# Prologue rework: first RMSNorm pipelined per 128-token tile, parameter-row loads split over two queues, input transposes reordered

A Trainium2 kernel in raw Bass, reviewed for correctness before it was run.

## The reference

~~~python
import jax, jax.numpy as jnp
from jax import lax
import numpy as np
D_MODEL = 1024
BATCH = 1
SEQ = 512
DEPTH = 1
W_A = 512
A_GROUPS = 8
A_CONV = 3
W_B = 1024
LRU_HEADS = 8
LRU_HEAD_DIM = W_B // LRU_HEADS
B_CONV = 4
LRU_C = 8.0
W_C = 512
POOL_WINDOWS = (2, 4, 8, 16)
POOL_GROUPS = len(POOL_WINDOWS)
POOL_GROUP_DIM = W_C // POOL_GROUPS
N_BRANCH = 3
SPLITS = [W_A, 2 * W_A, 3 * W_A, 3 * W_A + W_B, 3 * W_A + 2 * W_B,
          3 * W_A + 2 * W_B + W_C, 3 * W_A + 2 * W_B + W_C + D_MODEL,
          3 * W_A + 2 * W_B + W_C + 2 * D_MODEL]
IN_COLS = 3 * W_A + 2 * W_B + W_C + N_BRANCH * D_MODEL
N_GROUPS = 4
EXPERTS_PER_GROUP = 4
N_EXPERTS = N_GROUPS * EXPERTS_PER_GROUP
TOP_K = 2
D_EXPERT = 512
EPS = 1e-6
kernel_name = "hybrid_conv_lru_pool_hmoe"
def rmsnorm(x, g):
    xf = x.astype(jnp.float32)
    y = xf * lax.rsqrt(jnp.mean(xf * xf, axis=-1, keepdims=True) + EPS)
    return (y * g.astype(jnp.float32)).astype(x.dtype)
def causal_dwconv(x, w):
    k, c = w.shape
    return lax.conv_general_dilated(
        x, w[:, None, :].astype(x.dtype), window_strides=(1,), padding=[(k - 1, 0)],
        dimension_numbers=("NWC", "WIO", "NWC"), feature_group_count=c)
def rg_lru(x, w_a, b_a, w_x, b_x, lam):
    bsz, s, w = x.shape
    xh = x.reshape(bsz, s, LRU_HEADS, LRU_HEAD_DIM)
    r = jax.nn.sigmoid(jnp.einsum("bshi,hij->bshj", xh, w_a) + b_a).reshape(bsz, s, w)
    i = jax.nn.sigmoid(jnp.einsum("bshi,hij->bshj", xh, w_x) + b_x).reshape(bsz, s, w)
    log_a = -LRU_C * r.astype(jnp.float32) * jax.nn.softplus(-lam.astype(jnp.float32))
    a = jnp.exp(log_a)
    b = jnp.sqrt(-jnp.expm1(2.0 * log_a)) * (i * x).astype(jnp.float32)
    def combine(left, right):
        a_l, b_l = left
        a_r, b_r = right
        return a_r * a_l, a_r * b_l + b_r
    _, h = lax.associative_scan(combine, (a, b), axis=1)
    return h.astype(x.dtype)
def multiscale_pool(u):
    s = u.shape[1]
    cs = jnp.cumsum(u.astype(jnp.float32), axis=1)
    t = jnp.arange(1, s + 1, dtype=jnp.float32)
    outs = []
    for g, w in enumerate(POOL_WINDOWS):
        c = cs[..., g * POOL_GROUP_DIM:(g + 1) * POOL_GROUP_DIM]
        lag = jnp.pad(c, ((0, 0), (w, 0), (0, 0)))[:, :s]
        cnt = jnp.minimum(t, float(w))[None, :, None]
        outs.append((c - lag) / cnt)
    pooled = jnp.concatenate(outs, axis=-1)
    return (pooled - u.astype(jnp.float32)).astype(u.dtype)
def mixer_sublayer(h, w_in, conv_a_w, w_a_out, conv_b_w, conv_b_b, lru_wa, lru_ba,
                   lru_wx, lru_bx, lru_lambda, w_b_out, pool_w, pool_scale, w_c_out, w_o):
    bsz, s, _ = h.shape
    z = h @ w_in
    a_b, a_c, a_x, b_x, b_y, c_u, g_a, g_b, g_c = jnp.split(z, SPLITS, axis=-1)
    y_a = a_b * causal_dwconv(a_c * a_x, conv_a_w)
    xb = causal_dwconv(b_x, conv_b_w) + conv_b_b
    y_b = rg_lru(xb, lru_wa, lru_ba, lru_wx, lru_bx, lru_lambda) * jax.nn.gelu(b_y)
    pc = multiscale_pool(c_u).reshape(bsz, s, POOL_GROUPS, POOL_GROUP_DIM)
    y_c = jnp.einsum("bsgi,gij->bsgj", pc, pool_w).reshape(bsz, s, W_C) * pool_scale
    m = (jax.nn.sigmoid(g_a) * (y_a @ w_a_out)
         + jax.nn.sigmoid(g_b) * (y_b @ w_b_out)
         + jax.nn.sigmoid(g_c) * (y_c @ w_c_out))
    return m @ w_o
def hier_moe(h, w_grp, b_grp, w_exp, b_exp, w1, w3, w2):
    bsz, s, d = h.shape
    t = h.reshape(-1, d)
    n_tok = t.shape[0]
    grp_prob = jax.nn.softmax((t @ w_grp + b_grp).astype(jnp.float32), axis=-1)
    g_p, g_idx = lax.top_k(grp_prob, 1)
    exp_logits = (t @ w_exp + b_exp).astype(jnp.float32).reshape(n_tok, N_GROUPS, EXPERTS_PER_GROUP)
    sel = jnp.take_along_axis(exp_logits, g_idx[:, :, None], axis=1)[:, 0]
    e_val, e_idx = lax.top_k(sel, TOP_K)
    e_w = jax.nn.softmax(e_val, axis=-1) * g_p
    within = jnp.sum(jax.nn.one_hot(e_idx, EXPERTS_PER_GROUP, dtype=jnp.float32) * e_w[..., None], axis=1)
    gate = (jax.nn.one_hot(g_idx[:, 0], N_GROUPS, dtype=jnp.float32)[:, :, None]
            * within[:, None, :]).reshape(n_tok, N_EXPERTS).astype(h.dtype)
    out = jnp.zeros_like(t)
    for e in range(N_EXPERTS):
        hid = jax.nn.silu(t @ w1[e]) * (t @ w3[e])
        out = out + gate[:, e:e + 1] * (hid @ w2[e])
    return out.reshape(bsz, s, d)
def setup_inputs(seed: int = 0) -> dict:
    key = jax.random.key(seed)
    ks = jax.random.split(key, 32)
    def nrm(k, shape, scale):
        return jax.random.normal(k, shape, jnp.float32) * scale
    L, D = DEPTH, D_MODEL
    u = jax.random.uniform(ks[12], (L, W_B), jnp.float32, minval=0.9, maxval=0.999)
    sig = u ** (1.0 / LRU_C)
    lam = jnp.log(sig) - jnp.log1p(-sig)
    return {
        "x": nrm(ks[0], (BATCH, SEQ, D), 1.0),
        "norm1_g": 1.0 + nrm(ks[1], (L, D), 0.02),
        "w_in": nrm(ks[2], (L, D, IN_COLS), D ** -0.5),
        "conv_a_w": nrm(ks[3], (L, A_CONV, W_A), A_CONV ** -0.5),
        "w_a_out": nrm(ks[4], (L, W_A, D), W_A ** -0.5),
        "conv_b_w": nrm(ks[5], (L, B_CONV, W_B), B_CONV ** -0.5),
        "conv_b_b": nrm(ks[6], (L, W_B), 0.01),
        "lru_wa": nrm(ks[7], (L, LRU_HEADS, LRU_HEAD_DIM, LRU_HEAD_DIM), LRU_HEAD_DIM ** -0.5),
        "lru_ba": nrm(ks[8], (L, LRU_HEADS, LRU_HEAD_DIM), 0.01),
        "lru_wx": nrm(ks[9], (L, LRU_HEADS, LRU_HEAD_DIM, LRU_HEAD_DIM), LRU_HEAD_DIM ** -0.5),
        "lru_bx": nrm(ks[10], (L, LRU_HEADS, LRU_HEAD_DIM), 0.01),
        "lru_lambda": lam,
        "w_b_out": nrm(ks[11], (L, W_B, D), W_B ** -0.5),
        "pool_w": nrm(ks[13], (L, POOL_GROUPS, POOL_GROUP_DIM, POOL_GROUP_DIM), POOL_GROUP_DIM ** -0.5),
        "pool_scale": 1.0 + nrm(ks[14], (L, W_C), 0.02),
        "w_c_out": nrm(ks[15], (L, W_C, D), W_C ** -0.5),
        "w_o": nrm(ks[16], (L, D, D), D ** -0.5),
        "norm2_g": 1.0 + nrm(ks[17], (L, D), 0.02),
        "router_grp_w": nrm(ks[18], (L, D, N_GROUPS), D ** -0.5),
        "router_grp_b": nrm(ks[19], (L, N_GROUPS), 0.01),
        "router_exp_w": nrm(ks[20], (L, D, N_EXPERTS), D ** -0.5),
        "router_exp_b": nrm(ks[21], (L, N_EXPERTS), 0.01),
        "moe_w1": nrm(ks[22], (L, N_EXPERTS, D, D_EXPERT), D ** -0.5),
        "moe_w3": nrm(ks[23], (L, N_EXPERTS, D, D_EXPERT), D ** -0.5),
        "moe_w2": nrm(ks[24], (L, N_EXPERTS, D_EXPERT, D), D_EXPERT ** -0.5),
        "final_g": 1.0 + nrm(ks[25], (D,), 0.02),
    }
def reference(x, norm1_g, w_in, conv_a_w, w_a_out, conv_b_w, conv_b_b, lru_wa, lru_ba,
              lru_wx, lru_bx, lru_lambda, w_b_out, pool_w, pool_scale, w_c_out, w_o,
              norm2_g, router_grp_w, router_grp_b, router_exp_w, router_exp_b,
              moe_w1, moe_w3, moe_w2, final_g):
    for l in range(DEPTH):
        h = rmsnorm(x, norm1_g[l])
        x = x + mixer_sublayer(h, w_in[l], conv_a_w[l], w_a_out[l], conv_b_w[l], conv_b_b[l],
                               lru_wa[l], lru_ba[l], lru_wx[l], lru_bx[l], lru_lambda[l],
                               w_b_out[l], pool_w[l], pool_scale[l], w_c_out[l], w_o[l])
        h = rmsnorm(x, norm2_g[l])
        x = x + hier_moe(h, router_grp_w[l], router_grp_b[l], router_exp_w[l], router_exp_b[l],
                         moe_w1[l], moe_w3[l], moe_w2[l])
    return rmsnorm(x, final_g)
_drawn_inputs = setup_inputs
def setup_inputs(seed=0):
    import zlib
    import numpy as np
    out = dict(_drawn_inputs(seed))
    spreads = {}
    factors = {'lru_ba': 64.0,
     'lru_bx': 64.0,
     'pool_scale': 10.815,
     'router_grp_b': 19.173,
     'router_exp_b': 35.441,
     'final_g': 7.87,
     'conv_b_b': 4.33,
     'norm2_g': 3.691}
    for name, (base, spread) in spreads.items():
        noise = np.random.default_rng([zlib.crc32(name.encode()), seed]).standard_normal(out[name].shape)
        drawn = base * np.exp(spread * noise) if base else spread * noise
        out[name] = __import__('jax').numpy.asarray(drawn.astype(out[name].dtype))
    for name, factor in factors.items():
        out[name] = (out[name] * factor).astype(out[name].dtype)
    return out
~~~

## The kernel before

This version passed the check below.

Parts that the change does not touch are left out, as marked.

~~~python
from contextlib import ExitStack
import concourse.bass as bass
from concourse import mybir
P = 128
SEQ, D = 512, 1024
TT = SEQ // P
KD = D // P
NE, NG, EPG = 16, 4, 4
DE = 512
N = 512
RAW_SLOTS = 6
SUB_SLOTS = 4
EXTRAS = 7
SLOTS = (NE + EXTRAS) * P
WINDOWS = (2, 4, 8, 16)
BIG = 1.0e30
EPS = 1e-6
F32, F32R = mybir.dt.float32, mybir.dt.float32r
F16, I32, U32 = mybir.dt.float16, mybir.dt.int32, mybir.dt.uint32
ALU = mybir.AluOpType
ACT = mybir.ActivationFunctionType
AX_X = mybir.AxisListType.X
MUL, ADD, SUB = ALU.mult, ALU.add, ALU.subtract
JOBS = [
# ... lines 25 to 31 left out
NJ = len(JOBS)
TITLES = []
# ... lines 34 to 36 left out
JOB = {t: i for i, t in enumerate(TITLES)}
SUBS, CHUNK_OF_JOB = [], []
# ... lines 39 to 44 left out
MIX_CHUNKS, MIX_SUBS = _c, len(SUBS)
SUBS_BEFORE = [sum(1 for s in SUBS if s[0] < j) for j in range(NJ + 1)]
assert MIX_SUBS == SUBS_BEFORE[NJ]
ROWS = {}
# ... lines 49 to 53 left out
NROWS = _r
def trunk(nc, x, norm1_g, w_in, conv_a_w, w_a_out, conv_b_w, conv_b_b, lru_wa, lru_ba, lru_wx,
# ... lines 56 to 65 left out
    h2_dram = nc.dram_tensor("h2_rows", (SEQ, D), F32, kind="Internal").ap()
    y_dram = nc.dram_tensor("expert_rows", (SLOTS, D), F32, kind="Internal").ap()
    y_blocks = y_dram.rearrange("(b p) d -> b p d", p=P)
    with ExitStack() as ctx:
        def sb(name, shape, dt=F32):
            return ctx.enter_context(nc.sbuf_tensor(name, shape, dt))
        def sem(name):
            return ctx.enter_context(nc.semaphore(name))
        ps = ctx.enter_context(nc.psum_tensor("ps", [P, 8, N], F32))
# ... lines 75 to 132 left out
        def s(name):
            if name not in named:
                named[name] = sem(name)
            return named[name]
        reader = {"a_c": "act", "a_x": "dve", "a_b": "dve", "c_u": "act", "gate": "act", "pool": "both",
                  "a_out": "dve", "c_out": "dve", "b_out": "dve", "lru_r0": "act", "lru_i0": "act",
                  "lru_r1": "act", "lru_i1": "act", "b_x0": "both", "b_x1": "both", "b_y0": "act",
                  "b_y1": "act", "w_o": "dve"}
        def act_reads(j):
            return sum(reader[k] in ("act", "both") for k, _, _ in JOBS[:j + 1])
        def dve_reads(j):
            return sum(reader[k] in ("dve", "both") for k, _, _ in JOBS[:j + 1])
        def gate_of(g):
            return tb if g == 5 else sg
        def bank(j, q):
            return 4 * (j % 2) + q
        def col(name, i):
            r = ROWS[name] + i
            return cols[:, r:r + 1]
        def mix_sub(i):
            j, c, half, _ = SUBS[i]
            t = raw[:, c % RAW_SLOTS, 2 * half:2 * half + 2, :]
            if JOBS[j][0] == "pool":
                return raw[:, c % RAW_SLOTS, 0:1, :], 1
            return t, 2
        block = ctx.enter_context(nc.Block())
        def body_base(e):
            return (MIX_CHUNKS, MIX_SUBS, 0) if isinstance(e, int) and e == 0 else (MIX_CHUNKS + 4, MIX_SUBS + 8, e - 1)
        XTRA_BASE = (MIX_CHUNKS + 6 * NE, MIX_SUBS + 12 * NE)
        @block.sync
        def _(sp):
            def load(c0, turn, dst, src, subs_before):
                slot = c0 % RAW_SLOTS
                if subs_before is not None:
                    sp.wait_ge(lo_made, subs_before)
                sp.dma_start(dst, src).then_inc(raw_in[slot], 16)
            def chunk_end(c):
                if c < MIX_CHUNKS:
                    return sum(1 for q in SUBS if q[1] <= c)
                return MIX_SUBS + 2 * (c - MIX_CHUNKS + 1)
            for t in range(TT):
                sp.dma_start(m_rows[:, t, :], x_rows[t]).then_inc(s(f"x_in{t}"), 16)
            for j, (kind, arg, n) in enumerate(JOBS):
                for i in range((n + 1) // 2):
                    c = CHUNK_OF_JOB[j] + i
                    slot = c % RAW_SLOTS
                    free = chunk_end(c - RAW_SLOTS) if c >= RAW_SLOTS else None
                    dst = raw[:, slot, :, :]
                    if kind in ("lru_r0", "lru_r1"):
# ... lines 182 to 201 left out
                    load(c, 0, dst, src, free)
            def expert_chunk(c0, turn, src):
                load(c0, turn, raw[:, c0 % RAW_SLOTS, :, :], src,
                     12 * turn + chunk_end(c0 - RAW_SLOTS))
            for i, w in enumerate((w1_c, w1_c, w3_c, w3_c)):
                expert_chunk(MIX_CHUNKS + i, 0, w[0, i % 2])
            def body(e, last=False):
# ... lines 209 to 213 left out
                for i in range(2):
                    expert_chunk(c0 + (i if last else 4 + i), turn, w2_c[e - 1, i])
            with sp.Fori(1, NE) as e:
                body(e)
            body(NE, last=True)
            sp.wait_ge(s("extras_known"), 1)
            n_extra = sp.value_load(xtra_i[0:1, 8:9], min_val=0, max_val=EXTRAS)
            with sp.If(n_extra > 0):
                with sp.Fori(0, EXTRAS) as j:
                    with sp.If(n_extra > j):
                        e = sp.value_load(xtra_i[0:1, bass.ds(j, 1)], min_val=0, max_val=NE - 1)
                        c0 = XTRA_BASE[0]
                        for i, w in enumerate((w1_c, w1_c, w3_c, w3_c, w2_c, w2_c)):
                            expert_chunk(c0 + i, j, w[e, i % 2])
            for t in range(TT):
                sp.wait_ge(s("final_rows"), t + 1)
                sp.dma_start(out_rows[t], y_got[t][0]).then_inc(s(f"stored{t}"), 16)
            for t in range(TT):
                sp.wait_ge(s(f"stored{t}"), 16)
        @block.gpsimd
        def _(pool):
            nc.gpsimd.memset(ident[:, :], 0.0).then_inc(s("pool_step"), 1)
            pool.wait_ge(s("pool_step"), 1)
            nc.gpsimd.affine_select(out=ident[:, :], in_=ident[:, :], compare_op=ALU.not_equal, fill=1.0, base=0,
                                    pattern=[[-1, P]], channel_multiplier=1).then_inc(s("ident_made"), 1)
            pool.dma_start(w_r[:, :, 0:NG], router_grp_w[0].rearrange("(k p) g -> p k g", p=P)).then_inc(s("router_in"), 16)
            pool.dma_start(w_r[:, :, NG:20], router_exp_w[0].rearrange("(k p) g -> p k g", p=P)).then_inc(s("router_in"), 16)
            pool.dma_start(b_r[:, 0:NG], router_grp_b.partition_broadcast(P)).then_inc(s("router_in"), 16)
            pool.dma_start(b_r[:, NG:20], router_exp_b.partition_broadcast(P)).then_inc(s("router_in"), 16)
            nc.gpsimd.iota(slot_iota[:, :], pattern=[[1, P]], base=0, channel_multiplier=0,
                           allow_small_or_imprecise_dtypes=True).then_inc(s("iotas"), 1)
            nc.gpsimd.iota(tok_id[:, :], pattern=[[P, TT]], base=0, channel_multiplier=1,
                           allow_small_or_imprecise_dtypes=True).then_inc(s("iotas"), 1)
            nc.gpsimd.iota(rc[:, 0, :, :], pattern=[[0, TT], [1, NE]], base=-32, channel_multiplier=0,
                           allow_small_or_imprecise_dtypes=True).then_inc(s("iotas"), 1)
            nc.gpsimd.iota(rc[:, 1, :, :].rearrange("p t (g e) -> p t g e", e=EPG), pattern=[[0, TT], [1, NG], [0, EPG]],
                           base=-8, channel_multiplier=0, allow_small_or_imprecise_dtypes=True).then_inc(s("iotas"), 1)
            nc.gpsimd.iota(rc[:, 2, :, 0:NG], pattern=[[0, TT], [1, NG]], base=-8, channel_multiplier=0,
                           allow_small_or_imprecise_dtypes=True).then_inc(s("iotas"), 1)
            nc.gpsimd.iota(rc[:, 3, :, :], pattern=[[0, TT], [P, NE]], base=0, channel_multiplier=0,
                           allow_small_or_imprecise_dtypes=True).then_inc(s("iotas"), 1)
            nc.gpsimd.iota(cnt[:, 0, :], pattern=[[-P, NE]], base=(NE - 1) * P, channel_multiplier=0,
                           allow_small_or_imprecise_dtypes=True).then_inc(s("iotas"), 1)
            nc.gpsimd.iota(xtra[:, :, :], pattern=[[1, 8], [0, NE]], base=0, channel_multiplier=0,
                           allow_small_or_imprecise_dtypes=True).then_inc(s("iotas"), 1)
            nc.gpsimd.iota(inv_cnt[:, :, :], pattern=[[0, 4], [1, 16]], base=1, channel_multiplier=0,
                           allow_small_or_imprecise_dtypes=True).then_inc(s("iotas"), 1)
            nc.gpsimd.memset(eps_col[:, :], EPS).then_inc(s("eps_made"), 1)
            nc.gpsimd.memset(ones16[:, :], 1.0).then_inc(s("pool_step"), 1)
            pool.wait_ge(s("pool_step"), 2)
            nc.gpsimd.affine_select(out=ltri[:, :], in_=ones16[:, :], compare_op=ALU.is_gt, fill=0.0, base=0,
                                    pattern=[[1, P]], channel_multiplier=-1).then_inc(s("iotas"), 1)
            flat_x = x.rearrange("b t d -> (b t) d")
            pool.wait_ge(s("y_a"), 4)
            for at in range(NE * P, SLOTS, SEQ):
                n_rows = min(SEQ, SLOTS - at)
                pool.dma_start(y_dram[at:at + n_rows, :], flat_x[0:n_rows, :]).then_inc(s(f"filled{at}"), 16)
            for at in range(NE * P, SLOTS, SEQ):
                pool.wait_ge(s(f"filled{at}"), 16)
            pool.wait_ge(s("gated"), 24)
            pool.dma_start(norm2_row, norm2_g.partition_broadcast(P)).then_inc(s("norm_rows"), 16)
            pool.dma_start(final_row, final_g.rearrange("(l d) -> l d", l=1).partition_broadcast(P)).then_inc(s("norm_rows"), 16)
            pool.wait_ge(s("m_split"), 2)
            pool.dma_start(m_rows, x_rows.rearrange("t p d -> p t d")).then_inc(s("x_again"), 16)
            for t in range(TT):
                pool.wait_ge(s("h2"), t + 1)
# ... lines 280 to 282 left out
            def carry_waits(n):
                if not (isinstance(n, int) and n == 0):
                    pool.wait_ge(s("ticks"), n)
                nc.gpsimd.tensor_tensor(tick[:, :], ones16[:, 0:1], ones16[:, 0:1], MUL).then_inc(s("ticks"), 1)
            def gather(b, tick_no, first=False):
                pool.wait_ge(s("idx_made"), b + 1)
# ... lines 289 to 291 left out
                nc.gpsimd.indirect_dma_start(out=sel, out_offset=None, in_=h2_dram[:, :],
                                             in_offset=bass.IndirectOffsetOnAxis(ap=idx[:, 0:1], axis=0)
                                             ).then_inc(s("sel_in"), 16)
            def store(b, tick_no, rows_of=None):
                pool.wait_ge(s("y_act"), b + 1)
                pool.wait_ge(s("y_dve"), b + 1)
                carry_waits(tick_no)
                pool.dma_start(y_blocks[b], y_out if rows_of is None else rows_of).then_inc(s("y_stored"), 16)
            gather(0, 0, first=True)
            gather(1, 1)
# ... lines 302 to 323 left out
        def _(act):
            made = [0]
            def hi_sub(dst_slot, src, cols_n):
                nc.scalar.activation(w_hi[:, dst_slot, 0:cols_n, :], src, ACT.Copy).then_inc(hi_made, 1)
            def split_next():
                i = made[0]
# ... lines 330 to 334 left out
                    act.wait_ge(sub_used, i - SUB_SLOTS + 1)
                t, n = mix_sub(i)
                hi_sub(i % SUB_SLOTS, t, n)
                made[0] += 1
            def split_to(j):
                while made[0] < SUBS_BEFORE[min(j + 1, NJ)]:
                    split_next()
            def more(j):
                if made[0] < SUBS_BEFORE[min(j + 3, NJ)]:
                    split_next()
            def moe_hi(i0, turn, c0, k):
                c = c0 + k // 2
                act.wait_ge(raw_in[c % RAW_SLOTS], 16 * (turn + c // RAW_SLOTS + 1))
                act.wait_ge(sub_used, 12 * turn + (i0 + k - SUB_SLOTS + 1))
                hi_sub((i0 + k) % SUB_SLOTS, raw[:, c % RAW_SLOTS, 2 * (k % 2):2 * (k % 2) + 2, :], 2)
            for name, w, k in (("norm1_g", norm1_g, 8), ("conv_a_w", conv_a_w, 12), ("conv_b_w", conv_b_w, 32),
                               ("conv_b_b", conv_b_b, 8), ("lru_ba", lru_ba, 8), ("lru_bx", lru_bx, 8),
                               ("lru_lambda", lru_lambda, 8), ("pool_scale", pool_scale, 4)):
                src = w if len(w.shape) == 2 else w.rearrange("l a c -> l (a c)")
                act.dma_start(rows[ROWS[name]:ROWS[name] + k, :],
                               src.rearrange("l (r c) -> (l r) c", c=P)).then_inc(s("rows_in"), 16)
            for t in (0, 2):
                act.wait_ge(s(f"x_in{t}"), 16)
                nc.scalar.activation(flat["ta"][:, t // 2 * D:(t // 2 + 1) * D], m_rows[:, t, :],
                                     ACT.Square, accum_out=stat[:, 0, t:t + 1]).then_inc(s("sq1"), 1)
            act.wait_ge(s("ms1"), 1)
            nc.scalar.activation(stat[:, 2, :], stat[:, 1, :], ACT.Sqrt).then_inc(s("root1"), 1)
            act.wait_ge(s("rstd1"), 1)
            for t in (1, 3):
                nc.scalar.activation(m_rows[:, t, :], m_rows[:, t, :], ACT.Copy, scale=stat[:, 3, t:t + 1]).then_inc(s(f"x_scaled{t}"), 1)
            split_next()
            split_next()
            for k in range(KD):
                if k == 4 or k == 6:
                    split_next()
                act.wait_ge(s("x_turned"), k + 1)
                nc.scalar.activation(h_hi[:, k, :], ps[:, k, :], ACT.Identity, scale=col("norm1_g", k)).then_inc(s("h_hi"), 1)
            act.wait_ge(s("cols_made"), 1)
            lam = cols[:, ROWS["lru_lambda"]:ROWS["lru_lambda"] + KD]
            nc.scalar.activation(c8[:, 0, :], lam, ACT.Abs).then_inc(s("abs_lam"), 1)
            act.wait_ge(s("abs_lam"), 1)
            nc.scalar.activation(c8[:, 1, :], c8[:, 0, :], ACT.Exp, scale=-1.0).then_inc(s("exp_lam"), 1)
            def wait_job(j):
                act.wait_ge(job_done, j + 1)
            def hi_of(src, name_in, name_out, y0, src_wait=None):
                for q in range(4):
                    act.wait_ge(s(name_in), q + 1)
                    nc.scalar.activation(y_hi[:, y0 + q, :], src[:, q, :], ACT.Copy).then_inc(s(name_out), 1)
            for j, (kind, arg, n) in enumerate(JOBS):
                title = TITLES[j]
                split_to(j + 1)
                if kind == "a_c":
                    wait_job(j)
                    for q in range(4):
                        ins = nc.scalar.activation(tb[:, q, :], ps[:, bank(j, q), :], ACT.Copy).then_inc(s("a_c"), 1)
                    act.wait_ge(s("a_c"), 4)
                    act.sem_inc(act_read, 1)
                elif kind == "a_b":
                    hi_of(ta, "y_a", "y_a_hi", 0)
                elif kind == "c_u":
                    wait_job(j)
                    act.wait_ge(s("a_u"), 4)
                    for q in range(4):
                        nc.scalar.activation(tb[:, q, :], ps[:, bank(j, q), :], ACT.Copy).then_inc(s("c_u"), 1)
                    act.wait_ge(s("c_u"), 4)
                    act.sem_inc(act_read, 1)
# ... lines 401 to 412 left out
                elif kind == "pool":
                    wait_job(j)
                    for q in range(4):
                        nc.scalar.activation(y_hi[:, 4 + q, :], ps[:, bank(j, q), :], ACT.Identity,
                                             scale=col("pool_scale", q)).then_inc(s("y_c_hi"), 1)
                    act.wait_ge(s("y_c_hi"), 4)
                    act.sem_inc(act_read, 1)
                elif kind in ("b_x0", "b_x1"):
# ... lines 421 to 426 left out
                    for q in range(4):
                        c = 4 * g + q
                        nc.scalar.activation(ta[:, q, :], ps[:, bank(j, q), :], ACT.Identity,
                                             scale=col("conv_b_w", 3 * KD + c), bias=col("conv_b_b", c)).then_inc(s(f"x_b{g}_tap"), 1)
                    act.wait_ge(s(f"x_b{g}_tap"), 4)
                    act.sem_inc(act_read, 1)
                    hi_of(ta, f"x_b{g}", f"x_b{g}_hi", 4 * g)
                elif kind in ("lru_r0", "lru_r1"):
# ... lines 435 to 439 left out
                    for q in range(4):
                        nc.scalar.activation(tb[:, q, :], ps[:, bank(j, q), :], ACT.Sigmoid,
                                             bias=col("lru_ba", 4 * g + q)).then_inc(s(f"r{g}"), 1)
                    act.wait_ge(s(f"r{g}"), 4)
                    act.sem_inc(act_read, 1)
                elif kind in ("lru_i0", "lru_i1"):
                    g = arg
                    wait_job(j)
                    for q in range(4):
                        nc.scalar.activation(tc[:, q, :], ps[:, bank(j, q), :], ACT.Sigmoid,
                                             bias=col("lru_bx", 4 * g + q)).then_inc(s(f"i{g}"), 1)
                    act.wait_ge(s(f"i{g}"), 4)
                    act.sem_inc(act_read, 1)
# ... lines 453 to 458 left out
                    for q in range(4):
                        nc.scalar.activation(td[:, q, :], tb[:, q, :], ACT.Tanh,
                                             scale=c8[:, 8, 4 * g + q:4 * g + q + 1]).then_inc(s(f"t{g}"), 1)
                    more(j)
                    for q in range(4):
                        act.wait_ge(s(f"t{g}"), q + 1)
                        nc.scalar.activation(tb[:, q, :], tb[:, q, :], ACT.Exp,
                                             scale=c8[:, 9, 4 * g + q:4 * g + q + 1]).then_inc(s(f"a{g}"), 1)
                    more(j)
                    for q in range(4):
                        act.wait_ge(s(f"ratio{g}"), q + 1)
                        nc.scalar.activation(td[:, q, :], td[:, q, :], ACT.Sqrt, scale=2.0).then_inc(s(f"root_b{g}"), 1)
                elif kind in ("b_y0", "b_y1"):
                    g = arg // N - 5
                    wait_job(j)
                    act.wait_ge(s(f"ratio{g}"), 4)
                    for q in range(4):
                        nc.scalar.activation(ta[:, q, :], ps[:, bank(j, q), :], ACT.Gelu_apprx_tanh).then_inc(s(f"gelu{g}"), 1)
                    act.wait_ge(s(f"gelu{g}"), 4)
                    act.sem_inc(act_read, 1)
                    more(j)
                    hi_of(td, f"y_b{g}_prod", f"y_b{g}_hi", 4 * g)
                elif kind == "b_out":
                    act.wait_ge(job_done, JOB["gate5"] + 1)
                    for q in range(4):
                        act.wait_ge(s("m_sum"), 4 * arg + q + 1)
                        nc.scalar.activation(h_hi[:, 4 * arg + q, :], mt[:, 4 * arg + q, :], ACT.Copy).then_inc(s("m_hi"), 1)
            def root_of(t):
                act.wait_ge(s("x_mid"), t + 1)
                if t:
                    act.wait_ge(s("sq2"), t)
                nc.scalar.activation(flat["ta"][:, 0:D], m_rows[:, t, :], ACT.Square,
                                     accum_out=stat[:, 0, t:t + 1]).then_inc(s("sq2"), 1)
                act.wait_ge(s("ms2"), t + 1)
                nc.scalar.activation(stat[:, 2, t:t + 1], stat[:, 1, t:t + 1], ACT.Sqrt).then_inc(s("root2"), 1)
            def copy_h2_t(t):
                act.wait_ge(s("h2_turned"), t + 1)
# ... lines 496 to 498 left out
                nc.scalar.activation(h2_t[t % 2].rearrange("p k s -> p (k s)"),
                                     ps[:, b0:b0 + 2, :].rearrange("p a b -> p (a b)"), ACT.Copy).then_inc(s("h2_t"), 1)
            c0, i0 = MIX_CHUNKS, MIX_SUBS
            root_of(0)
# ... lines 503 to 516 left out
            def sel_hi(b):
                act.wait_ge(s("sel_turned"), b + 1)
                nc.scalar.activation(h_hi[:, :, 0:P], ps[:, 4:6, :].rearrange("p a (k s) -> p (a k) s", s=P),
                                     ACT.Copy).then_inc(s("sel_hi"), 1)
            def silu_of(b, first=False):
                act.wait_ge(s("h1"), b + 1)
# ... lines 523 to 525 left out
            def hid_hi(b):
                act.wait_ge(s("hid_turned"), b + 1)
                nc.scalar.activation(h_hi[:, 0:4, P:2 * P], ps[:, 6, :].rearrange("p (k s) -> p k s", s=P),
                                     ACT.Copy).then_inc(s("hid_hi"), 1)
            def y_half(b, first=False, last=False):
                act.wait_ge(s("y"), b + 1)
                if not first and not last:
                    act.wait_ge(s("y_stored"), 16 * b)
                nc.scalar.activation((y_last if last else y_out)[:, 0:N], ps[:, 2, :], ACT.Copy).then_inc(s("y_act"), 1)
            sel_hi(0)
            for k in range(4, 8):
# ... lines 537 to 561 left out
            act.wait_ge(s("extras_known"), 1)
            n_extra = act.value_load(xtra_i[0:1, 8:9], min_val=0, max_val=EXTRAS)
            with act.If(n_extra > 0):
                with act.Fori(0, EXTRAS) as j:
                    with act.If(n_extra > j):
                        b = NE + j
                        cx, ix = XTRA_BASE
                        sel_hi(b)
                        for k in range(8):
                            moe_hi(ix, j, cx, k)
                        silu_of(b)
                        for k in range(8, 12):
                            moe_hi(ix, j, cx, k)
                        hid_hi(b)
                        y_half(b)
            act.wait_ge(s("eps_made"), 1)
            nc.scalar.activation(stat[:, 5, 0:1], eps_col[:, :], ACT.Sqrt).then_inc(s("table_in"), 1)
            for t in range(TT):
                act.wait_ge(s("merged"), t + 1)
                if t:
                    act.wait_ge(s("sq3"), t)
                nc.scalar.activation(flat["tb"][:, 0:D], m_rows[:, t, :], ACT.Square,
                                     accum_out=stat[:, 4, t:t + 1]).then_inc(s("sq3"), 1)
                act.wait_ge(s("sq3"), t + 1)
                nc.scalar.activation(stat[:, 6, t:t + 1], stat[:, 4, t:t + 1], ACT.Sqrt, scale=1.0 / D,
                                     bias=eps_col[:, :]).then_inc(s("root3"), 1)
        @block.vector
        def _(dve):
            made = [0]
            steps = [0]
            V = nc.vector
            def link(ins):
                steps[0] += 1
                ins.then_inc(s("dve_step"), 1)
                dve.wait_ge(s("dve_step"), steps[0])
            def lo_sub(slot, src, n):
                V.tensor_tensor(w_lo[:, slot, 0:n, :], src, w_hi[:, slot, 0:n, :], SUB).then_inc(lo_made, 1)
            def split_next():
                i = made[0]
                dve.wait_ge(hi_made, i + 1)
                t, n = mix_sub(i)
                lo_sub(i % SUB_SLOTS, t, n)
                made[0] += 1
            def split_to(j):
                while made[0] < SUBS_BEFORE[min(j + 1, NJ)]:
                    split_next()
            def more(j):
                if made[0] < SUBS_BEFORE[min(j + 3, NJ)]:
                    split_next()
            def moe_lo(i0, turn, c0, k):
                dve.wait_ge(hi_made, 12 * turn + (i0 + k + 1))
                c = c0 + k // 2
                lo_sub((i0 + k) % SUB_SLOTS, raw[:, c % RAW_SLOTS, 2 * (k % 2):2 * (k % 2) + 2, :], 2)
            for t in (1, 3):
                dve.wait_ge(s(f"x_in{t}"), 16)
                V.tensor_tensor_reduce(out=flat["tb"][:, t // 2 * D:(t // 2 + 1) * D], in0=m_rows[:, t, :], in1=m_rows[:, t, :],
                                       scale=1.0, scalar=0.0, op0=MUL, op1=ADD,
                                       accum_out=stat[:, 0, t:t + 1]).then_inc(s("sq1"), 1)
            dve.wait_ge(s("sq1"), TT)
            V.tensor_scalar(stat[:, 1, :], stat[:, 0, :], 1.0 / D, EPS, MUL, ADD).then_inc(s("ms1"), 1)
            dve.wait_ge(s("root1"), 1)
            V.reciprocal(stat[:, 3, :], stat[:, 2, :]).then_inc(s("rstd1"), 1)
            dve.wait_ge(s("rstd1"), 1)
            for t in (0, 2):
                V.tensor_scalar(m_rows[:, t, :], m_rows[:, t, :], stat[:, 3, t:t + 1], None, MUL).then_inc(s(f"x_scaled{t}"), 1)
            dve.wait_ge(s("rows_turned"), 1)
            V.tensor_copy(cols[:, :], ps[:, 7, 0:NROWS]).then_inc(s("cols_made"), 1)
            split_next()
            split_next()
            for k in range(KD):
                if k == 4 or k == 6:
                    split_next()
                dve.wait_ge(s("h_hi"), k + 1)
                V.scalar_tensor_tensor(out=h_lo[:, k, :], in0=ps[:, k, :], scalar=col("norm1_g", k),
                                       in1=h_hi[:, k, :], op0=MUL, op1=SUB).then_inc(s("h_lo"), 1)
            dve.wait_ge(s("iotas"), 10)
            for g, w in enumerate(WINDOWS):
                link(V.tensor_scalar(inv_cnt[:, g, :], inv_cnt[:, g, :], float(w), None, ALU.min))
            link(V.reciprocal(inv_cnt[:, :, :], inv_cnt[:, :, :]))
            dve.wait_ge(s("exp_lam"), 1)
            lam = cols[:, ROWS["lru_lambda"]:ROWS["lru_lambda"] + KD]
            e_, z, z2, q_ = c8[:, 1, :], c8[:, 2, :], c8[:, 3, :], c8[:, 4, :]
            link(V.tensor_scalar(z, e_, 2.0, None, ADD))
            link(V.reciprocal(z, z))
            link(V.tensor_tensor(z, z, e_, MUL))
            link(V.tensor_tensor(z2, z, z, MUL))
            link(V.tensor_scalar(q_, z2, 1.0 / 17, None, MUL))
            for d in (15, 13, 11, 9, 7, 5, 3):
                link(V.scalar_tensor_tensor(out=q_, in0=q_, scalar=1.0 / d, in1=z2, op0=ADD, op1=MUL))
# ... lines 651 to 653 left out
            link(V.tensor_scalar(c8[:, 8, :], c8[:, 6, :], 8.0, None, MUL))
            V.tensor_scalar(c8[:, 9, :], c8[:, 6, :], -8.0, None, MUL).then_inc(s("c8_made"), 1)
            def wait_job(j):
                dve.wait_ge(job_done, j + 1)
            def lo_of(src, name_hi, name_out, y0):
                for q in range(4):
                    dve.wait_ge(s(name_hi), q + 1)
                    V.tensor_tensor(y_lo[:, y0 + q, :], src[:, q, :], y_hi[:, y0 + q, :], SUB).then_inc(s(name_out), 1)
            for j, (kind, arg, n) in enumerate(JOBS):
                split_to(j + 1)
                title = TITLES[j]
                if kind == "a_x":
# ... lines 666 to 671 left out
                    for q in range(4):
                        V.tensor_scalar(td[:, q, :], tc[:, q, :], col("conv_a_w", 8 + q), None, MUL).then_inc(s("conv_a"), 1)
                    for tap in (1, 2):
                        more(j)
# ... lines 676 to 680 left out
                elif kind == "a_b":
                    wait_job(j)
                    dve.wait_ge(s("conv_a"), 12)
                    for q in range(4):
                        V.tensor_tensor(ta[:, q, :], ps[:, bank(j, q), :], td[:, q, :], MUL).then_inc(s("y_a"), 1)
                    dve.wait_ge(s("y_a"), 4)
                    dve.sem_inc(dve_read, 1)
# ... lines 688 to 742 left out
                elif kind in ("b_x0", "b_x1"):
                    g = arg // N - 3
                    wait_job(j)
                    for tap in (1, 2, 3):
                        for q in range(4):
# ... lines 748 to 752 left out
                            ins = V.scalar_tensor_tensor(out=ta[:, q, tap:], in0=ps[:, bank(j, q), 0:SEQ - tap],
                                                         scalar=col("conv_b_w", (3 - tap) * KD + c), in1=ta[:, q, tap:],
                                                         op0=MUL, op1=ADD)
                            ins.then_inc(s(f"x_b{g}") if tap == 3 else s(f"x_b{g}_sum"), 1)
                    dve.wait_ge(s(f"x_b{g}"), 4)
                    dve.sem_inc(dve_read, 1)
                    lo_of(ta, f"x_b{g}_hi", f"x_b{g}_lo", 4 * g)
                elif kind in ("lru_i0", "lru_i1"):
                    g = arg
                    for q in range(4):
                        dve.wait_ge(s(f"i{g}"), q + 1)
                        V.tensor_tensor(tc[:, q, :], tc[:, q, :], ta[:, q, :], MUL).then_inc(s(f"ix{g}"), 1)
                    more(j)
                    for q in range(4):
# ... lines 767 to 769 left out
                        link(V.reciprocal(ta[:, q, :], ta[:, q, :]))
                        V.tensor_tensor(td[:, q, :], td[:, q, :], ta[:, q, :], MUL).then_inc(s(f"ratio{g}"), 1)
                        if q % 2 == 0:
                            more(j)
# ... lines 774 to 778 left out
                elif kind in ("b_y0", "b_y1"):
                    g = arg // N - 5
                    for q in range(4):
                        dve.wait_ge(s(f"y_b{g}_scan"), q + 1)
                        dve.wait_ge(s(f"gelu{g}"), q + 1)
                        V.tensor_tensor(td[:, q, :], tc[:, q, :], ta[:, q, :], MUL).then_inc(s(f"y_b{g}_prod"), 1)
                    lo_of(td, f"y_b{g}_hi", f"y_b{g}_lo", 4 * g)
                elif kind == "w_o" and arg == 0:
# ... lines 787 to 795 left out
            for t in range(TT):
# ... lines 797 to 799 left out
                dve.wait_ge(s("sq2"), t + 1)
                V.tensor_scalar(stat[:, 1, t:t + 1], stat[:, 0, t:t + 1], 1.0 / D, EPS, MUL, ADD).then_inc(s("ms2"), 1)
                dve.wait_ge(s("root2"), t + 1)
                link(V.reciprocal(stat[:, 3, t:t + 1], stat[:, 2, t:t + 1]))
# ... lines 804 to 867 left out
            def slots(b):
                dve.wait_ge(s("idx_sum"), b)
                V.tensor_scalar(pos_rel[:, :, :], pos_rel[:, :, :], -float(P), None, ADD).then_inc(s("pos_moved"), 1)
                dve.wait_ge(s("pos_moved"), b)
                V.tensor_tensor(slot_of, slot_iota[:, :].unsqueeze(1).to_broadcast([P, 2 * TT, P]),
# ... lines 873 to 892 left out
            def y_half(b, first=False, last=False):
                dve.wait_ge(s("y"), b + 1)
                if not first and not last:
                    dve.wait_ge(s("y_stored"), 16 * b)
                V.tensor_copy((y_last if last else y_out)[:, N:D], ps[:, 3, :]).then_inc(s("y_dve"), 1)
            link(V.tensor_copy(pos_i[:, :, :], pos_rel[:, :, :]))
            slots(1)
# ... lines 900 to 961 left out
            def merge(t):
                o = m_rows[:, t, :]
                for k in range(2):
                    dve.wait_ge(s(f"y_got{t}{k}"), 16)
                    ins = V.scalar_tensor_tensor(out=o, in0=y_got[t][k], scalar=r1[:, 9 + k, t:t + 1], in1=o, op0=MUL, op1=ADD)
                    if k == 0:
                        link(ins)
                    else:
                        ins.then_inc(s("merged"), 1)
            def final_of(t):
                dve.wait_ge(s("root3"), t + 1)
                link(V.reciprocal(stat[:, 7, t:t + 1], stat[:, 6, t:t + 1]))
                V.scalar_tensor_tensor(out=y_got[t][0], in0=m_rows[:, t, :], scalar=stat[:, 7, t:t + 1], in1=final_row,
                                       op0=MUL, op1=MUL).then_inc(s("final_rows"), 1)
            for t in range(TT):
                merge(t)
                if t:
                    final_of(t - 1)
            final_of(TT - 1)
        @block.tensor
        def _(pe):
            T = nc.tensor
            def three(o, a_hi, a_lo, b_hi, b_lo, start, stop):
                T.matmul(o, a_hi, b_hi, start=start, stop=False)
                T.matmul(o, a_hi, b_lo, start=False, stop=False)
                return T.matmul(o, a_lo, b_hi, start=False, stop=stop)
            pe.wait_ge(s("ident_made"), 1)
            pe.wait_ge(s("rows_in"), 8 * 16)
            T.transpose(ps[:, 7, 0:NROWS], rows[:, :], ident[0:NROWS, 0:NROWS]).then_inc(s("rows_turned"), 1)
            for t in range(TT):
                pe.wait_ge(s(f"x_scaled{t}"), 1)
                for k in range(KD):
                    if t == 0 and k == 7:
                        pe.wait_ge(s("cols_made"), 1)
                    ins = T.transpose(ps[:, k, t * P:(t + 1) * P], m_rows[:, t, k * P:(k + 1) * P], ident[:, :])
                    if t == TT - 1:
                        ins.then_inc(s("x_turned"), 1)
            def sub_ready(i):
                pe.wait_ge(lo_made, i + 1)
            def turn_h2(t):
                pe.wait_ge(s("h2"), t + 1)
                if t == 0:
                    pe.wait_ge(dve_read, dve_reads(JOB["w_o0"]))
                if t >= 2:
                    pe.wait_ge(s("h2_t"), t - 1)
                for k in range(KD):
                    ins = T.transpose(ps[:, bank(JOB["w_o0"], 2 * (t % 2) + k // 4), (k % 4) * P:(k % 4 + 1) * P],
                                      h2_nat[t % 2][:, k * P:(k + 1) * P], ident[:, :])
                ins.then_inc(s("h2_turned"), 1)
            def route(t):
                if t == 0:
                    pe.wait_ge(s("router_in"), 64)
                pe.wait_ge(s("h2_t"), t + 1)
                pe.wait_ge(s("x_mid"), t + 1)
                for k in range(KD):
                    ins = T.matmul(ps[:, bank(JOB["w_o1"], t), 0:20], h2_t[t % 2][:, k, :], w_r[:, k, :],
                                   start=(k == 0), stop=(k == KD - 1))
                ins.then_inc(s("logits"), 1)
            sub = [0]
# ... lines 1021 to 1214 left out
_INS = ["x", "norm1_g", "w_in", "conv_a_w", "w_a_out", "conv_b_w", "conv_b_b", "lru_wa", "lru_ba", "lru_wx",
        "lru_bx", "lru_lambda", "w_b_out", "pool_w", "pool_scale", "w_c_out", "w_o", "norm2_g", "router_grp_w",
        "router_grp_b", "router_exp_w", "router_exp_b", "moe_w1", "moe_w3", "moe_w2", "final_g"]
def kernel(**inputs):
# ... lines 1219 to 1224 left out
    for name in _INS:
        a = _np.ascontiguousarray(inputs[name])
        arrays[f"in_{name}_dram"] = a
        args.append(nc.dram_tensor(f"in_{name}_dram", a.shape, _mybir.dt.from_np(a.dtype), kind="ExternalInput").ap())
    args.append(nc.dram_tensor("out_0_dram", (1, SEQ, D), F32, kind="ExternalOutput").ap())
# ... lines 1230 to 1233 left out
~~~

## The change

The change shortens the start of the kernel. Each 128-token tile is squared, rooted, scaled and transposed as soon as its load arrives, with mean and epsilon folded into the Sqrt activation and the Sqrt table loaded early. The eight parameter-row loads are shared between the scalar and GpSimd queues. The transpose of those rows into bank 7 moves behind the first three token tiles, and the eighth column block of x is transposed last, once bank 7 has been emptied.

~~~diff
--- before.py
+++ after.py
@@ -154,8 +154,16 @@
             t = raw[:, c % RAW_SLOTS, 2 * half:2 * half + 2, :]
             if JOBS[j][0] == "pool":
                 return raw[:, c % RAW_SLOTS, 0:1, :], 1
             return t, 2
+        ROW_PARAMS = (("conv_b_w", conv_b_w, 32), ("norm1_g", norm1_g, 8), ("conv_a_w", conv_a_w, 12),
+                      ("pool_scale", pool_scale, 4), ("conv_b_b", conv_b_b, 8), ("lru_ba", lru_ba, 8),
+                      ("lru_bx", lru_bx, 8), ("lru_lambda", lru_lambda, 8))
+        def load_rows(engine, params, arrived):
+            for name, w, k in params:
+                src = w if len(w.shape) == 2 else w.rearrange("l a c -> l (a c)")
+                engine.dma_start(rows[ROWS[name]:ROWS[name] + k, :],
+                                 src.rearrange("l (r c) -> (l r) c", c=P)).then_inc(s(arrived), 16)
         block = ctx.enter_context(nc.Block())
         def body_base(e):
             return (MIX_CHUNKS, MIX_SUBS, 0) if isinstance(e, int) and e == 0 else (MIX_CHUNKS + 4, MIX_SUBS + 8, e - 1)
         XTRA_BASE = (MIX_CHUNKS + 6 * NE, MIX_SUBS + 12 * NE)
@@ -231,12 +239,14 @@
             for t in range(TT):
                 sp.wait_ge(s(f"stored{t}"), 16)
         @block.gpsimd
         def _(pool):
+            nc.gpsimd.memset(eps_col[:, :], EPS).then_inc(s("eps_made"), 1)
             nc.gpsimd.memset(ident[:, :], 0.0).then_inc(s("pool_step"), 1)
             pool.wait_ge(s("pool_step"), 1)
             nc.gpsimd.affine_select(out=ident[:, :], in_=ident[:, :], compare_op=ALU.not_equal, fill=1.0, base=0,
                                     pattern=[[-1, P]], channel_multiplier=1).then_inc(s("ident_made"), 1)
+            load_rows(pool, ROW_PARAMS[4:], "more_rows_in")
             pool.dma_start(w_r[:, :, 0:NG], router_grp_w[0].rearrange("(k p) g -> p k g", p=P)).then_inc(s("router_in"), 16)
             pool.dma_start(w_r[:, :, NG:20], router_exp_w[0].rearrange("(k p) g -> p k g", p=P)).then_inc(s("router_in"), 16)
             pool.dma_start(b_r[:, 0:NG], router_grp_b.partition_broadcast(P)).then_inc(s("router_in"), 16)
             pool.dma_start(b_r[:, NG:20], router_exp_b.partition_broadcast(P)).then_inc(s("router_in"), 16)
@@ -257,9 +267,8 @@
             nc.gpsimd.iota(xtra[:, :, :], pattern=[[1, 8], [0, NE]], base=0, channel_multiplier=0,
                            allow_small_or_imprecise_dtypes=True).then_inc(s("iotas"), 1)
             nc.gpsimd.iota(inv_cnt[:, :, :], pattern=[[0, 4], [1, 16]], base=1, channel_multiplier=0,
                            allow_small_or_imprecise_dtypes=True).then_inc(s("iotas"), 1)
-            nc.gpsimd.memset(eps_col[:, :], EPS).then_inc(s("eps_made"), 1)
             nc.gpsimd.memset(ones16[:, :], 1.0).then_inc(s("pool_step"), 1)
             pool.wait_ge(s("pool_step"), 2)
             nc.gpsimd.affine_select(out=ltri[:, :], in_=ones16[:, :], compare_op=ALU.is_gt, fill=0.0, base=0,
                                     pattern=[[1, P]], channel_multiplier=-1).then_inc(s("iotas"), 1)
@@ -346,23 +355,19 @@
                 c = c0 + k // 2
                 act.wait_ge(raw_in[c % RAW_SLOTS], 16 * (turn + c // RAW_SLOTS + 1))
                 act.wait_ge(sub_used, 12 * turn + (i0 + k - SUB_SLOTS + 1))
                 hi_sub((i0 + k) % SUB_SLOTS, raw[:, c % RAW_SLOTS, 2 * (k % 2):2 * (k % 2) + 2, :], 2)
-            for name, w, k in (("norm1_g", norm1_g, 8), ("conv_a_w", conv_a_w, 12), ("conv_b_w", conv_b_w, 32),
-                               ("conv_b_b", conv_b_b, 8), ("lru_ba", lru_ba, 8), ("lru_bx", lru_bx, 8),
-                               ("lru_lambda", lru_lambda, 8), ("pool_scale", pool_scale, 4)):
-                src = w if len(w.shape) == 2 else w.rearrange("l a c -> l (a c)")
-                act.dma_start(rows[ROWS[name]:ROWS[name] + k, :],
-                               src.rearrange("l (r c) -> (l r) c", c=P)).then_inc(s("rows_in"), 16)
-            for t in (0, 2):
-                act.wait_ge(s(f"x_in{t}"), 16)
-                nc.scalar.activation(flat["ta"][:, t // 2 * D:(t // 2 + 1) * D], m_rows[:, t, :],
-                                     ACT.Square, accum_out=stat[:, 0, t:t + 1]).then_inc(s("sq1"), 1)
-            act.wait_ge(s("ms1"), 1)
-            nc.scalar.activation(stat[:, 2, :], stat[:, 1, :], ACT.Sqrt).then_inc(s("root1"), 1)
-            act.wait_ge(s("rstd1"), 1)
-            for t in (1, 3):
-                nc.scalar.activation(m_rows[:, t, :], m_rows[:, t, :], ACT.Copy, scale=stat[:, 3, t:t + 1]).then_inc(s(f"x_scaled{t}"), 1)
+            act.wait_ge(s("eps_made"), 1)
+            nc.scalar.activation(stat[:, 5, 0:1], eps_col[:, :], ACT.Sqrt).then_inc(s("table_in"), 1)
+            load_rows(act, ROW_PARAMS[:4], "rows_in")
+            for t in range(TT):
+                if t % 2 == 0:
+                    act.wait_ge(s(f"x_in{t}"), 16)
+                    nc.scalar.activation(flat["ta"][:, t // 2 * D:(t // 2 + 1) * D], m_rows[:, t, :],
+                                         ACT.Square, accum_out=stat[:, 0, t:t + 1]).then_inc(s(f"sq1_{t}"), 1)
+                act.wait_ge(s(f"sq1_{t}"), 1)
+                nc.scalar.activation(stat[:, 2, t:t + 1], stat[:, 0, t:t + 1], ACT.Sqrt, scale=1.0 / D,
+                                     bias=eps_col[:, :]).then_inc(s("root1"), 1)
             split_next()
             split_next()
             for k in range(KD):
                 if k == 4 or k == 6:
@@ -573,9 +578,9 @@
                         for k in range(8, 12):
                             moe_hi(ix, j, cx, k)
                         hid_hi(b)
                         y_half(b)
-            act.wait_ge(s("eps_made"), 1)
+            act.wait_ge(s("table_in"), 1)
             nc.scalar.activation(stat[:, 5, 0:1], eps_col[:, :], ACT.Sqrt).then_inc(s("table_in"), 1)
             for t in range(TT):
                 act.wait_ge(s("merged"), t + 1)
                 if t:
@@ -611,20 +616,23 @@
             def moe_lo(i0, turn, c0, k):
                 dve.wait_ge(hi_made, 12 * turn + (i0 + k + 1))
                 c = c0 + k // 2
                 lo_sub((i0 + k) % SUB_SLOTS, raw[:, c % RAW_SLOTS, 2 * (k % 2):2 * (k % 2) + 2, :], 2)
-            for t in (1, 3):
+            def square(t):
                 dve.wait_ge(s(f"x_in{t}"), 16)
                 V.tensor_tensor_reduce(out=flat["tb"][:, t // 2 * D:(t // 2 + 1) * D], in0=m_rows[:, t, :], in1=m_rows[:, t, :],
                                        scale=1.0, scalar=0.0, op0=MUL, op1=ADD,
-                                       accum_out=stat[:, 0, t:t + 1]).then_inc(s("sq1"), 1)
-            dve.wait_ge(s("sq1"), TT)
-            V.tensor_scalar(stat[:, 1, :], stat[:, 0, :], 1.0 / D, EPS, MUL, ADD).then_inc(s("ms1"), 1)
-            dve.wait_ge(s("root1"), 1)
-            V.reciprocal(stat[:, 3, :], stat[:, 2, :]).then_inc(s("rstd1"), 1)
-            dve.wait_ge(s("rstd1"), 1)
-            for t in (0, 2):
-                V.tensor_scalar(m_rows[:, t, :], m_rows[:, t, :], stat[:, 3, t:t + 1], None, MUL).then_inc(s(f"x_scaled{t}"), 1)
+                                       accum_out=stat[:, 0, t:t + 1]).then_inc(s(f"sq1_{t}"), 1)
+            def scale(t):
+                dve.wait_ge(s("root1"), t + 1)
+                link(V.reciprocal(stat[:, 3, t:t + 1], stat[:, 2, t:t + 1]))
+                V.tensor_scalar(m_rows[:, t, :], m_rows[:, t, :], stat[:, 3, t:t + 1], None, MUL).then_inc(s("x_scaled"), 1)
+            scale(0)
+            square(1)
+            scale(1)
+            scale(2)
+            square(3)
+            scale(3)
             dve.wait_ge(s("rows_turned"), 1)
             V.tensor_copy(cols[:, :], ps[:, 7, 0:NROWS]).then_inc(s("cols_made"), 1)
             split_next()
             split_next()
@@ -984,19 +992,25 @@
             def three(o, a_hi, a_lo, b_hi, b_lo, start, stop):
                 T.matmul(o, a_hi, b_hi, start=start, stop=False)
                 T.matmul(o, a_hi, b_lo, start=False, stop=False)
                 return T.matmul(o, a_lo, b_hi, start=False, stop=stop)
+            def turn_x(t, k):
+                return T.transpose(ps[:, k, t * P:(t + 1) * P], m_rows[:, t, k * P:(k + 1) * P], ident[:, :])
             pe.wait_ge(s("ident_made"), 1)
-            pe.wait_ge(s("rows_in"), 8 * 16)
-            T.transpose(ps[:, 7, 0:NROWS], rows[:, :], ident[0:NROWS, 0:NROWS]).then_inc(s("rows_turned"), 1)
             for t in range(TT):
-                pe.wait_ge(s(f"x_scaled{t}"), 1)
-                for k in range(KD):
-                    if t == 0 and k == 7:
-                        pe.wait_ge(s("cols_made"), 1)
-                    ins = T.transpose(ps[:, k, t * P:(t + 1) * P], m_rows[:, t, k * P:(k + 1) * P], ident[:, :])
+                if t == TT - 1:
+                    pe.wait_ge(s("rows_in"), 4 * 16)
+                    pe.wait_ge(s("more_rows_in"), 4 * 16)
+                    T.transpose(ps[:, 7, 0:NROWS], rows[:, :], ident[0:NROWS, 0:NROWS]).then_inc(s("rows_turned"), 1)
+                pe.wait_ge(s("x_scaled"), t + 1)
+                for k in range(KD - 1):
+                    ins = turn_x(t, k)
                     if t == TT - 1:
                         ins.then_inc(s("x_turned"), 1)
+            pe.wait_ge(s("cols_made"), 1)
+            for t in range(TT):
+                ins = turn_x(t, KD - 1)
+            ins.then_inc(s("x_turned"), 1)
             def sub_ready(i):
                 pe.wait_ge(lo_made, i + 1)
             def turn_h2(t):
                 pe.wait_ge(s("h2"), t + 1)
~~~

## The check

The check is the build for the chip, then a run in the instruction-level simulator with its race detector on. The run must end, and the outputs must be finite and agree with the reference within bounds. The ways it can end:

A. it passes
B. a data race: two accesses to the same memory (SBUF, PSUM or DRAM) that nothing orders, a PSUM bank conflict among them
C. a semaphore race: a wait that different increments can meet, or an increment or clear that is not ordered with a wait and can change what the wait sees
D. deadlock or hang: instructions wait on each other for ever, whether the build finds the cycle, the simulator stops, or the run times out
E. NaN or inf turns up in an output or on the way
F. wrong values: finite, but they differ from the reference by more than the check allows
G. a read of memory that was never written or still holds another tile's data, or an access out of bounds
H. the build refuses the kernel: no space, an operand or instruction that the hardware rules do not allow, or a check of the builder such as low-precision accumulation
I. the chip stops the program with an error

## The review, before the run

**RMSNorm chain, deadlock.** ACT runs tile 0 alone: `x_in0`, Square, `sq1_0`, Sqrt, `root1`=1. DVE runs `scale(0)` then `square(1)`, which gives ACT `sq1_1`, and `root1` becomes 2. ACT does tile 2 alone. DVE reaches `square(3)` after `scale(2)`, which needs only `root1`≥3. No cycle.

**Counts.**
- `root1` gets four increments, all from ACT, against waits of `t + 1`.
- `x_scaled` gets four, all from DVE in tile order.
- `x_turned` gets seven in the t=3 pass plus one at the end, so eight, as ACT expects.
- `rows_in` and `more_rows_in` each get 4*16, and PE waits for both totals.
- `table_in` is incremented twice by ACT, with a wait for 1 in between.

**In-place scaling of `m_rows`.** The Square of tile t precedes `sq1_t`, then the Sqrt, then `root1`, then the DVE multiply. PE reads after `x_scaled`. The reciprocal goes through `link`, so the `[P,1]` scalar is complete before use. Scratch halves in `ta` and `tb` are disjoint.

**eps_col.** It is the first GpSimd memset; ACT waits for `eps_made` before either use. Safe.

**Bank 7.** PE writes the parameter rows there; DVE copies after `rows_turned`; PE writes x into bank 7 only after `pe.wait_ge(s("cols_made"), 1)`. Safe.

**Row loads.** Destinations come from `ROWS[name]`, so the new order of `ROW_PARAMS` moves nothing. The split covers all eight parameters once.

**Second possible cycle.** DVE waits for `rows_turned` after `scale(3)`. PE issues that transpose after tile 2, needing only `x_scaled`≥3 and the row loads. No cycle.

**Numerics.** Sqrt(sum/D + eps) is the same formula, and the end of the kernel already uses it.

**cols: least trusted.** DVE writes it with `V.tensor_copy(cols[:, :], ps[:, 7, 0:NROWS])`, signalling `cols_made`. ACT reads it as `scale=col("norm1_g", k)` in the `h_hi` loop. The only wait in front of that read is `act.wait_ge(s("x_turned"), k + 1)`; ACT's own `act.wait_ge(s("cols_made"), 1)` stands after the loop.

In the old version that sufficed. PE waited for `cols_made` at t=0, k=7, and all `x_turned` increments came at t=3, so `x_turned`≥1 implied `cols_made`.

The new PE code increments `x_turned` for k=0..6 in the t=3 pass, and only afterwards waits for `cols_made`. Tracing back from ACT's k=0 read: `x_turned`≥1 comes from a PE transpose, which needed `x_scaled`≥4, which comes from the multiply in `scale(3)`. The copy into `cols` is the next DVE instruction after that multiply, so it is not in this history. `rows_turned` releases the copy but does not show that it finished.

The two `split_next()` calls add no edge. They depend on the raw loads, and the first four sub-slots need no release. Seven reads of `cols` (k=0..6) are therefore unordered with its only write; k=7 alone is still covered.

DVE's `h_lo` reads are safe, since DVE waits on `cols_made` nowhere but wrote `cols` itself and waits for `h_hi` from ACT.

In likely timing ACT spends about two microseconds on two 1024-element splits, while DVE's copy is a few hundred nanoseconds, so values may come out right. The race detector does not depend on that luck. If ACT won, it would read never-written NaN, a smaller chance of G or E. The repair is to move ACT's `cols_made` wait above the `h_hi` loop.

Chances: A 4%, B 88%, C 2%, D 1%, E 2%, F 1%, G 1%, H 1%, I 0%.

Forecast: B

## The result

The version failed with a data race.

~~~text
RaceCondition: Single-core race (core 0)
READ(cols) without proper synchronization with prior op WRITE(cols) which is DVE instruction #13, but this READ is only synchronized with DVE instructions through #12.
Prior Instruction I-1435 : DVE TensorCopy wait:S[rows_turned]>=1 out=[dt.float32@cols_set:[[88, 128], [1, 88]]] in=[dt.float32@ps_set+3584:[[4096, 128], [1, 88]]]  update:S[cols_made]++1
Current Instruction I-512 : ACT Activation wait:S[x_turned]>=1 out=[dt.float32r@h_hi_set:[[4096, 128], [1, 512]]] in=[dt.float32@ps_set:[[4096, 128], [1, 512]], 0, dt.float32@cols_set:[[88, 128], [1, 1]], 0] func=ActivationFunctionType.Identity  update:S[h_hi]++1
~~~

## The repair

A later version passed the same check. Against the failing version:

~~~diff
--- before.py
+++ after.py
@@ -363,24 +363,24 @@
                 if t % 2 == 0:
                     act.wait_ge(s(f"x_in{t}"), 16)
                     nc.scalar.activation(flat["ta"][:, t // 2 * D:(t // 2 + 1) * D], m_rows[:, t, :],
                                          ACT.Square, accum_out=stat[:, 0, t:t + 1]).then_inc(s(f"sq1_{t}"), 1)
                 act.wait_ge(s(f"sq1_{t}"), 1)
                 nc.scalar.activation(stat[:, 2, t:t + 1], stat[:, 0, t:t + 1], ACT.Sqrt, scale=1.0 / D,
                                      bias=eps_col[:, :]).then_inc(s("root1"), 1)
             split_next()
             split_next()
+            act.wait_ge(s("cols_made"), 1)
             for k in range(KD):
                 if k == 4 or k == 6:
                     split_next()
                 act.wait_ge(s("x_turned"), k + 1)
                 nc.scalar.activation(h_hi[:, k, :], ps[:, k, :], ACT.Identity, scale=col("norm1_g", k)).then_inc(s("h_hi"), 1)
-            act.wait_ge(s("cols_made"), 1)
             lam = cols[:, ROWS["lru_lambda"]:ROWS["lru_lambda"] + KD]
             nc.scalar.activation(c8[:, 0, :], lam, ACT.Abs).then_inc(s("abs_lam"), 1)
             act.wait_ge(s("abs_lam"), 1)
             nc.scalar.activation(c8[:, 1, :], c8[:, 0, :], ACT.Exp, scale=-1.0).then_inc(s("exp_lam"), 1)
             def wait_job(j):
                 act.wait_ge(job_done, j + 1)
             def hi_of(src, name_in, name_out, y0, src_wait=None):
                 for q in range(4):
                     act.wait_ge(s(name_in), q + 1)
~~~

## Which parts matter

Each of these was run through the same check:

- only the part of the repair at lines 372 to 372 (from `for k in range(KD):`) of the failing version: passed the check
- only the part of the repair at lines 377 to 377 (from `act.wait_ge(s("cols_made"), 1)`) of the failing version: failed with a data race, as before

## Why

The fault is a dependency that used to arrive indirectly and no longer does. `cols` is written once in the prologue, by DVE: `V.tensor_copy(cols[:, :], ps[:, 7, 0:NROWS]).then_inc(s("cols_made"), 1)`. ACT reads it in the `h_hi` loop as `scale=col("norm1_g", k)`. The only wait at that read is `act.wait_ge(s("x_turned"), k + 1)`, and ACT's own `act.wait_ge(s("cols_made"), 1)` stands after the loop.

Before the change this was enough. PE waited for `cols_made` at `if t == 0 and k == 7:` and raised `x_turned` only at `t == TT - 1`. Every value of `x_turned` therefore implied that the copy had finished.

The change keeps a PE wait for `cols_made`, because bank 7 must be emptied before x is transposed into it, but moves that wait later. In the t=3 pass PE now raises `x_turned` for k=0 to 6, and only then executes `pe.wait_ge(s("cols_made"), 1)`. Only the eighth increment still carries the old meaning.

The history of the first read is short. `x_turned` at 1 comes from a PE transpose that waited for `x_scaled` at 4. That value comes from the multiply in `scale(3)`, and in DVE's code the next engine instruction is the copy into `cols`. PE issued the `rows_turned` transpose earlier, which allows the copy to start but does not show that it ended.

The message matches this. The write is DVE instruction #13, and the read is ordered only through #12. The reader waits on `S[x_turned]>=1`, writes the start of `h_hi` and reads the start of `ps`, which is k=0. By the same argument k=1 to 6 are unordered too, although the checker names only the first read.

The repair puts `act.wait_ge(s("cols_made"), 1)` in front of `for k in range(KD):`. The run with this insertion alone passed. The run with only the deletion of the later wait failed as before.

The insertion is a cure and not a silencer. ACT now waits for the semaphore that the copy itself raises. It adds no cycle, because everything the copy needs from ACT stands before the new wait, and none of it depends on `h_hi`.

The deleted line is tidying. Even in the failing version it was implied at that point, since `x_turned` at 8 comes after PE's wait for `cols_made`.

The evidence does not settle which engine would win, or what values would follow. The run stopped at the race.

It also does not show whether DVE's own `h_lo` reads of `cols` were ordered in the failing version. They wait on `h_hi`, which for k=0 to 6 did not follow `cols_made` there; with the insertion it does.

## On a chip

Yes, potentially: the Trainium skill's architecture page says that engines synchronise only through semaphores and that unsynchronised access to the same memory is a real hazard, and the code gives no order for these reads. If ACT came first, `h_hi` would be scaled by whatever bytes `cols` held. How often ACT would come first, and how far the `h_lo` residual would absorb a wrong `h_hi`, was not run.

## The review in hindsight

The review named the fault, the two engines, the buffer and the repair. The deciding step was to trace ACT's first read back through `x_turned` and `x_scaled` to the multiply in `scale(3)`, and to note that "The copy into `cols` is the next DVE instruction after that multiply, so it is not in this history." The message's #12 and #13 say the same. Comparing with the old PE loop explained why the same ACT code used to be safe.

One clearance is weak: "DVE's `h_lo` reads are safe, since DVE waits on `cols_made` nowhere but wrote `cols` itself and waits for `h_hi` from ACT." In the failing version `h_hi` was not ordered after `cols_made` for k=0 to 6, which is the very edge the review had just found missing. Having written `cols` itself does not settle it either: the Trainium skill's VectorE page reports stale reads between consecutive instructions of that engine with no semaphore between them. It also reports that one intervening instruction removed them, and two `lo_sub` instructions stand between the copy and the first `h_lo` read, but the review did not argue from that. The `link` helper in the code puts a semaphore wait behind other DVE results. The forecast did not rest on that step.

## What to carry to other kernels

When a change moves a wait on one engine, list every consumer on other engines that was ordered through it, not only the access the wait visibly protects. Here the wait for `cols_made` on PE guarded bank 7, and it also ordered ACT's reads of `cols` by way of `x_turned`. For each semaphore value a reader waits on, trace back to the last producer instruction it implies, and check that the write does not come after that instruction. If it does, wait on the producer's own semaphore before the first read. For a DMA, an earlier place in the queue is no proof that the data has landed, so look for a wait on its own completion.
